# A change to a kernel

A Trainium2 kernel in raw Bass. Each change is traced through the code before it is run; then its result is given, and at the end why.

## The inputs

From the reference program:

~~~python
D_MODEL = 1024
BATCH = 1
SEQ = 1024
DEPTH = 2
N_MIXERS = 4
BLOCK = 128
CONV_K = 4
ROPE_THETA = 10000.0
EPS = 1e-6
LN_EPS = 1e-5
DEEPNORM_ALPHA = (2 * DEPTH) ** 0.25
DEEPNORM_BETA = (8 * DEPTH) ** -0.25
GDN_HEADS = 8
GDN_DK = 128
GDN_DV = 128
GDN_CHUNK = 64
GDN_QK = GDN_HEADS * GDN_DK
GDN_V = GDN_HEADS * GDN_DV
GDN_CONV = 2 * GDN_QK + GDN_V
GDN_IN = GDN_CONV + GDN_V + 2 * GDN_HEADS
SWA_HEADS = 16
SWA_KV_HEADS = 2
SWA_HD = 64
SWA_WINDOW = 128
SWA_Q = SWA_HEADS * SWA_HD
SWA_KV = SWA_KV_HEADS * SWA_HD
SWA_IN = SWA_Q + 2 * SWA_KV + SWA_Q
FOX_HEADS = 16
FOX_HD = 64
FOX_W = FOX_HEADS * FOX_HD
FOX_IN = 4 * FOX_W + FOX_HEADS
MLSTM_HEADS = 8
MLSTM_DQK = 64
MLSTM_DV = 128
MLSTM_CHUNK = 64
MLSTM_QKW = MLSTM_HEADS * MLSTM_DQK
MLSTM_V = MLSTM_HEADS * MLSTM_DV
MLSTM_IN = 2 * MLSTM_QKW + 3 * MLSTM_V + 2 * MLSTM_HEADS
kernel_name = "hybrid_interleaved_gdn_swa_fox_mlstm"
~~~

The reference program's inputs, by name, type and shape:

~~~text
x: float32 [1, 1024, 1024]
a_w_in: float32 [1, 1024, 4112]
a_conv: float32 [1, 4, 3072]
a_a_log: float32 [1, 8]
a_dt_bias: float32 [1, 8]
a_norm_g: float32 [1, 128]
a_w_out: float32 [1, 1024, 1024]
b_w_in: float32 [1, 1024, 2304]
b_sinks: float32 [1, 16]
b_w_out: float32 [1, 1024, 1024]
c_w_in: float32 [0, 1024, 4112]
c_f_bias: float32 [0, 16]
c_q_norm: float32 [0, 64]
c_k_norm: float32 [0, 64]
c_w_out: float32 [0, 1024, 1024]
d_w_in: float32 [0, 1024, 4112]
d_conv: float32 [0, 4, 1024]
d_gate_bias: float32 [0, 16]
d_norm_g: float32 [0, 128]
d_w_out: float32 [0, 1024, 1024]
ln_g: float32 [2, 1024]
ln_b: float32 [2, 1024]
~~~

## The kernel

This version passes the check below. Parts that the changes do not touch are left out, as marked.

~~~python
from contextlib import ExitStack
import numpy as np
import concourse.bass as bass
from concourse import mybir
F32 = mybir.dt.float32
F32R = mybir.dt.float32r
I32 = mybir.dt.int32
ALU = mybir.AluOpType
ACT = mybir.ActivationFunctionType
P = 128
SEQ = 1024
DM = 1024
NT = SEQ // P
NK = DM // P
HALF = 512
ALPHA = float(4 ** 0.25)
# ... lines 17 to 26 left out
SH = 16
HD = 64
# ... lines 29 to 31 left out
UNITS = SH // 4 * NT
# ... lines 33 to 38 left out
GROUP_BANKS = [2, 3, 6, 7, 5, 6, 7, 4, 0, 1, 2, 3] + [5 + n % 3 for n in range(NK)]
BAND = 5
WIDE = 32 * BAND
GATE_BANK, VALUE_BANK = 0, 5
PAIRS = UNITS // 2
# ... lines 44 to 49 left out
AT_PE = {"TQ": [0.574],
# ... lines 51 to 53 left out
          "L": [2.324, 2.35, 2.393, 2.413],
          "S": [2.415, 2.437, 2.458, 2.483, 2.503, 2.53, 2.548, 2.578, 2.602, 2.625, 2.651, 2.671, 2.693, 2.716,
                2.74, 2.764, 2.788, 2.813, 2.834, 2.856, 2.879, 2.907, 2.926, 2.947]}
AT_ACT = {"TQ": [0.5875],
# ... lines 58 to 60 left out
          "L": [2.32, 2.285, 2.406, 2.582],
# ... lines 62 to 65 left out
AT_DVE = {"TK": [0.9413],
# ... lines 67 to 70 left out
          "L": [2.343, 2.346, 2.462, 2.439],
# ... lines 72 to 87 left out
GATE_SPLIT = 10
FIRST_LOGITS, FIRST_MAXIMA, FIRST_EXPONENTIALS = (14, 16), (15, 17), (16, 18)
REFILL_AT = 8
OUT_BANKS = (0, 2, 4, 0, 2, 0, 2, 0)
EARLY, EARLY_OUT = (3, 3), (3, 3)
OUT_SLOT = ((0, 1, 2, 0, 1, 0, 1, 3), (0, 1, 0, 1, 0, 1, 0, 1))
def unit(v):
    k = v // 2
    return k, (k + v + 1) % 2, k // NT, k % NT
def place(k, x):
    return 2 * k + (k + x + 1) % 2
def last_rows_bank(k):
    return 4 if k >= PAIRS - 2 else 1 + 2 * (k % 2)
APPLIED = [8 * c + 2 * j + b for c in range(2) for b in range(2) for j in range(4)]
APPLY_AT = {4: (0, 2), 5: (4,), 6: (6,), 8: (1, 3), 9: (5, 7), 12: (8, 10), 13: (12,), 14: (14,)}
ZG_SLOT = (0, 1, 2, 3, 4, 0, 2, 2, 4, 3, 0, 2, 1, 4, 5, 5)
def gate_before(g):
    earlier = [m for m in range(g) if ZG_SLOT[m] == ZG_SLOT[g]]
    return APPLIED.index(earlier[-1]) + 1 if earlier else 0
def last_use(i, k):
# ... lines 108 to 113 stand in the diff
    return range(WR, SLICES) if n == REFILL_AT else ()
def slices_after(n):
    return {2: (4, 5), 3: (6, 7), 4: (8,)}.get(n, ())
def is_value(n):
    return n < KV_GROUPS and n % 2 == 1
def rope_of(n):
    return n // 2 if n < KV_GROUPS else n - 2
def tile_of(n):
    return (n - KV_GROUPS) // 2, n % 2
def plan(at, lag):
    events = []
    for g in range(2 * TILES):
        t0 = GROUP * g
        for q in range(0, GROUP, STEP):
            events.append((t0 + q, 0, ("mm", g, q)))
        end = t0 + GROUP - 0.5
        events.append((end, 1, ("end", g, 0)))
        if g % 2 == 0 and g // 2 + 1 < TILES:
            events.append((t0 + 6.6, 1, ("weights", g // 2 + 1, 0)))
            events.append((t0 + 6.8, 1, ("low", g // 2 + 1, 0)))
# ... lines 134 to 141 left out
    for h in range(-1, GH):
        for kind, places in at.items():
            for i, place in enumerate(places):
# ... lines 145 to 152 left out
class Link:
    def __init__(self, eng, sem):
        self.eng, self.sem, self.n = eng, sem, 0
    def next(self, ins):
        ins.then_inc(self.sem, 1)
        self.n += 1
    def wait(self):
        self.eng.wait_ge(self.sem, self.n)
def hybrid_trunk(nc, x, a_w_in, a_conv, a_a_log, a_dt_bias, a_norm_g, a_w_out, b_w_in, b_sinks, b_w_out,
# ... lines 162 to 166 left out
    gc_rows = nc.dram_tensor("gc_rows", [16, HALF], F32).ap()
# ... lines 168 to 172 left out
    with ctx:
# ... lines 174 to 179 left out
        ps = ctx.enter_context(nc.psum_tensor("ps", [P, 8, HALF], F32))
# ... lines 181 to 185 left out
        st = ExitStack()
# ... lines 187 to 201 left out
        gt = o_flat[:, HALF:SEQ].rearrange("p (a h c) -> p a h c", a=8, h=GH)
# ... lines 203 to 207 left out
        conv = [tok[:, 6, HALF * i:HALF * (i + 1)] for i in range(2)]
# ... lines 209 to 223 left out
        xs = sbuf(st, "xs", [P, 2, HALF + CONV_K - 1])
        th = sbuf(st, "th", [P, HALF])
# ... lines 226 to 230 left out
        low_rows = [tok[:, 5, 0:HALF], qT[2][:, 0:HALF]]
        low_cols = [tok[:, 5, HALF:SEQ], qT[2][:, HALF:SEQ]]
# ... lines 233 to 235 left out
        st = ExitStack()
# ... lines 237 to 243 left out
        raw_at = 4 * (NK + 2 * (NK - 1)) * DM + 512
        stp = ExitStack()
        ws_hi = sbuf(stp, "ws_hi", [P, WR, HALF], F32R)
        ws_lo = sbuf(stp, "ws_lo", [P, WR, HALF], F32R)
# ... lines 248 to 252 left out
        swapped = sbuf(stp, "swapped", [P, 2, HALF])
        vv = sbuf(stp, "vv", [P, NT, P])
# ... lines 255 to 257 left out
        sbuf(late, "beside_late", [P, (2 * WR - 2) * HALF])
        swapped_late = sbuf(late, "swapped_late", [P, HALF])
# ... lines 260 to 265 left out
        zt = sbuf(stz, "zt", [P, HALF])
# ... lines 267 to 271 left out
        room1 = sbuf(stz, "room1", [P, (raw_at - 512 - 12 * DM - taken[0]) // 4])
        zg = sbuf(stz, "zg", [P, 6, HALF])
# ... lines 274 to 286 left out
        st = ExitStack()
        lng = sbuf(st, "lng", [P, DM])
        lnb = sbuf(st, "lnb", [P, DM])
        xres = sbuf(st, "xres", [P, 2, DM])
        yr = sbuf(st, "yr", [P, 2, DM])
        kv_hi = sbuf(st, "kv_hi", [P, NK, 2 * P], F32R)
        wo_hi, wo_lo = [None] * NK, [None] * NK
        for k in range(1, 5):
            wo_hi[k] = sbuf(st, f"wo_hi{k}", [P, DM], F32R)
        early = ExitStack()
        wo_early = sbuf(early, "wo_early", [P, DM])
        early.close()
        taken[0] -= 4 * DM
        wo_hi[5] = sbuf(st, "wo_hi5", [P, DM], F32R)
        for k in range(1, 3):
            wo_lo[k] = sbuf(st, f"wo_lo{k}", [P, DM], F32R)
        for k in range(6, NK):
            wo_hi[k] = sbuf(st, f"wo_hi{k}", [P, DM], F32R)
        for k in range(3, NK):
            wo_lo[k] = sbuf(st, f"wo_lo{k}", [P, DM], F32R)
        stats = sbuf(st, "stats", [P, 2, 2, 6])
        mv = sbuf(st, "mv", [P, 2, 4])
        third = ExitStack()
        beside = sbuf(third, "beside", [P, 96])
        wo_third = sbuf(third, "wo_third", [P, DM])
        third.close()
        taken[0] -= 4 * (96 + DM)
        again = ExitStack()
        beside_again = sbuf(again, "beside_again", [P, 96])
        wo_lo_first = sbuf(again, "wo_lo_first", [P, DM], F32R)
        again.close()
        taken[0] -= 4 * (96 + DM)
        ws_raw = sbuf(st, "ws_raw", [P, 2, HALF])
        gap = sbuf(st, "gap", [P, (spare_at - taken[0]) // 4])
        wo_raw = sbuf(st, "wo_raw", [P, 2, DM])
        wo_hi[0] = sbuf(st, "wo_hi0", [P, DM], F32R)
        wo_lo[0] = sbuf(st, "wo_lo0", [P, DM], F32R)
# ... lines 324 to 403 left out
        L = []
        for i in range(2):
            L.append({n: sem(f"l{i}_{n}") for n in
                      ("ohi", "olo", "wohi", "wolo", "y", "params", "yev", "st", "sqrt", "dve", "ln")})
            if i == 0:
                L[i].update({n: sem(f"l{i}_{n}") for n in ("xtr", "xhi", "xlo")})
                L[i]["x"] = [sem(f"l{i}_x{j}") for j in range(2)]
            else:
                L[i]["o"] = [sem(f"l{i}_o{j}") for j in range(2)]
            L[i]["wr"] = [sem(f"l{i}_wr{j}") for j in range(max(OUT_SLOT[i]) + 1)]
        q_c = sem("q_const")
        q_small = sem("q_small")
# ... lines 416 to 442 left out
        s_norm = sem("s_norm")
# ... lines 444 to 469 left out
        def _(sp):
# ... lines 471 to 513 left out
            def out_stage(i):
                s = L[i]
# ... lines 516 to 522 left out
                        sp.wait_ge(z_group, 2 * (NK - 1))
                    j = OUT_SLOT[i][k]
                    if j in OUT_SLOT[i][:k]:
                        sp.wait_ge(s["wolo"], last_use(i, k) + 1)
                    elif i == 0 and j == 3:
                        sp.wait_ge(s_gated, 2 * GH)
                    sp.dma_start(out_raw[i][j], w_out[i][k * P:(k + 1) * P, :]).then_inc(s["wr"][j], 16)
                sp.wait_ge(s["olo"], NK)
                sp.dma_start(lng[:, :], ln_g[i].partition_broadcast(P)).then_inc(s["params"], 16)
                sp.dma_start(lnb[:, :], ln_b[i].partition_broadcast(P)).then_inc(s["params"], 16)
                for t in range(NT):
                    if i == 0:
                        if t >= 2:
                            sp.wait_ge(s["yev"], 2 * (t - 1))
                        sp.dma_start(xres[:, t % 2, :], x[0, t * P:(t + 1) * P, :]).then_inc(s["x"][t % 2], 16)
                        if t == 3 or t == NT - 1:
                            b = t // 4
                            if b:
                                sp.wait_ge(q_kvlo, 1)
                            else:
                                sp.wait_ge(s_gated, 2 * GH)
# ... lines 544 to 553 stand in the diff
            sp.dma_start(vv[:, :, 0:HD], rope_cos.rearrange("(t p) d -> p t d", p=P)).then_inc(q_small, 16)
            sp.dma_start(vv[:, :, HD:P], rope_sin.rearrange("(t p) d -> p t d", p=P)).then_inc(q_small, 16)
            sp.dma_start(sinks[:, :], b_sinks[0].partition_broadcast(P)).then_inc(q_small, 16)
            sp.wait_ge(q_kvlo, 2)
            for n in range(SLICES):
                if n >= 2:
                    sp.wait_ge(q_lo, n - 1)
                bl, k = n // NK, n % NK
                sp.dma_start(ws_raw[:, n % 2, :], wb[k * P:(k + 1) * P, HALF * bl:HALF * (bl + 1)])\
                  .then_inc(q_raw[n % 2], 16)
            sp.wait_ge(q_val, 2)
            sp.dma_start(v_rows_out.rearrange("t p d -> p t d"), vv[:, :, :]).then_inc(s_vd, 16)
            for j in range(NK):
                if j == 2:
                    sp.wait_ge(s_vd, 16)
                    sp.wait_ge(q_group, QK_GROUPS)
                    for a in range(4):
                        sp.dma_start(v_rows[32 * a:32 * a + 32, :, :],
                                     v_rows_out.rearrange("t (b i) d -> i (t b) d", b=4)).then_inc(s_vr, 16)
                if j:
                    sp.wait_ge(z_los, j)
# ... lines 575 to 581 stand in the diff
            steps.next(pool.memset(ident[:, :], 0.0))
            steps.next(pool.memset(tri, 1.0))
            steps.next(pool.memset(w_raw[:, :, 16:P], 0.0))
            steps.next(pool.memset(xs[:, 0, 0:CONV_K - 1], 0.0))
            steps.wait()
            steps.next(pool.affine_select(out=ident[:, :], in_=ident[:, :], compare_op=ALU.not_equal, fill=1.0,
                                          base=0, pattern=[[-1, P]], channel_multiplier=1))
            steps.next(pool.affine_select(out=tri, in_=tri, compare_op=ALU.is_ge, fill=0.0,
                                          base=0, pattern=[[1, P]], channel_multiplier=-1))
            for q in range(8):
                steps.next(pool.memset(xT[q // 4][:, 2 * (q % 4):2 * (q % 4) + 2, :], 0.0))
            inner = Link(pool, s_pool)
            def mask_decay(h):
                pool.wait_ge(s_gcb, 16 * (h + 1))
                pool.affine_select(out=decay[:, :, :], in_=decay[:, :, :], compare_op=ALU.is_ge, fill=NEG,
                                   base=0, pattern=[[0, NT], [1, P]], channel_multiplier=-1).then_inc(s_mask, 1)
            def scale_values(h):
                pool.wait_ge(s_rk, h + 1)
                pool.wait_ge(s_vin, 64 * (h + 1))
                pool.tensor_tensor(v_tok[h % 2][:, :, :, :], v_tok[h % 2][:, :, :, :],
                                   sc["rk"][:, h, :].unsqueeze(1).unsqueeze(3).broadcast_to([P, 4, NT, 32]), ALU.mult)\
                    .then_inc(s_vs, 1)
            def scale_output(h):
                pool.wait_ge(s_orec, h + 1)
                pool.tensor_tensor(o_tok[:, :, :], o_tok[:, :, :],
                                   sc["aq"][:, h, :].unsqueeze(2).broadcast_to([P, NT, P]), ALU.mult)\
# ... lines 608 to 610 left out
            for h in range(GH):
# ... lines 612 to 614 left out
                inner.wait()
                for g in range(4):
                    inner.next(pool.memset(flat[32 * g:32 * g + 32, g:256:36], 1.0))
                inner.wait()
                pool.wait_ge(s_pb, 64 * (h + 1))
                for m in range(31):
                    w, rows = 31 - m, m // 4 + 1
                    part = rank1[:, 0:rows * w].rearrange("p (a b) -> p a b", a=rows)
                    inner.next(pool.tensor_tensor(part, inverse[:, 0:rows, m:m + 1].broadcast_to([P, rows, w]),
                                                  blocks[:, m:m + 1, m + 1:32].broadcast_to([P, rows, w]), ALU.mult))
                    inner.wait()
                    last = pool.tensor_tensor(inverse[:, 0:rows, m + 1:32], inverse[:, 0:rows, m + 1:32], part, ALU.add)
                    if m < 30:
                        inner.next(last)
                        inner.wait()
# ... lines 630 to 637 left out
            pool.wait_ge(L[0]["xlo"], 2 * NT)
            steps = Link(pool, q_c)
            steps.next(pool.memset(kd[:, :, 0:P], 0.0))
            steps.next(pool.memset(corner[:, :, :], 0.0))
            steps.wait()
            steps.next(pool.affine_select(out=corner[:, 0, :], in_=corner[:, 0, :], compare_op=ALU.is_gt, fill=NEG,
                                          base=0, pattern=[[1, P]], channel_multiplier=-1))
            steps.next(pool.affine_select(out=corner[:, 1, :], in_=corner[:, 1, :], compare_op=ALU.is_ge, fill=NEG,
                                          base=0, pattern=[[-1, P]], channel_multiplier=1))
            steps.next(pool.memset(first_band[:, :], 0.0))
            steps.wait()
            for a in range(4):
                rows = slice(32 * a, 32 * a + 32)
                steps.next(pool.tensor_copy(edges[rows, :, :], corner[rows, :, rows]))
                steps.wait()
                steps.next(pool.tensor_copy(first_band[rows, WIDE - 32:WIDE], corner[rows, 1, rows]))
                steps.wait()
                steps.next(pool.memset(first_band[rows, 0:P - 32 * a], NEG))
                steps.wait()
            pool.wait_ge(z_his, 1)
            pool.wait_ge(q_lo, SLICES)
            pool.tensor_tensor(z_lo[0][:, :, :], z_raw[:, :, :], z_hi[0][:, :, :].bitcast(F32), ALU.subtract)\
                .then_inc(z_los, 1)
            def low_gate(j):
                pool.wait_ge(z_his, j + 1)
                if j >= 2:
                    pool.wait_ge(z_group, 2 * (j - 1))
                pool.tensor_tensor(z_lo[j % 2][:, :, :], z_raw[:, :, :], z_hi[j % 2][:, :, :].bitcast(F32),
                                   ALU.subtract).then_inc(z_los, 1)
            for v in range(UNITS):
                k, x, c, n = unit(v)
                probs = logit[k % 2][x][:, :, 0:WIDE]
                pool.wait_ge(s_rden, v + 1)
                pool.tensor_tensor(probs, probs, sm["rden"][:, k % 2, x, :].unsqueeze(2).broadcast_to([P, 4, WIDE]),
# ... lines 672 to 677 stand in the diff
            def project_input_gates(b, k0):
                for k in range(k0, k0 + NK // 2):
                    for j in range(2):
                        mm = pe.matmul(ps[:, INPUT_GATE_BANKS[b], :], w_hi[1][:, k, :],
                                       (act_hi, act_lo)[j][:, k, HALF * b:HALF * (b + 1)],
                                       start=(k == 0 and j == 0), stop=(k == NK - 1 and j == 1))
                if k0:
                    mm.then_inc(s_gates, 1)
            def project(g, q):
                w, b = g // 2, g % 2
                if q == 0:
                    pe.wait_ge(s_whi, w + 2)
                    pe.wait_ge(s_wlo, w + 2)
                    if g == 1:
                        pe.wait_ge(s_gev, 1)
                    elif g >= 2:
                        bank_free(pe, g - 2)
                for i in range(q, q + STEP):
                    k, j = i // PASSES, i % PASSES
                    lhs = (w_hi, w_hi, w_lo)[j][w % 2]
                    rhs = (act_hi, act_lo, act_hi)[j]
                    mm = pe.matmul(ps[:, g % 2, :], lhs[:, k, :], rhs[:, k, HALF * b:HALF * (b + 1)],
# ... lines 700 to 767 left out
            def turn(src, banks, done):
                for i in range(2):
# ... lines 770 to 772 left out
                    mm.then_inc(done, 1)
            def scores(h, pair):
# ... lines 775 to 784 left out
                for i in range(2):
                    cut = slice((2 * pair + i) * P, (2 * pair + i + 1) * P)
                    at = 2 * P * i
                    pe.matmul(ps[:, SCORE_BANKS[pair], at:at + P], kT[h % 3][:, cut], kT[h % 3][:, cut],
                              start=True, stop=True)
                    mm = pe.matmul(ps[:, SCORE_BANKS[pair], at + P:at + 2 * P], kT[h % 3][:, cut], qT[h % 3][:, cut],
                                   start=True, stop=True)
                mm.then_inc(s_kk, 1)
            def level(h, i):
# ... lines 794 to 807 left out
                for c in range(NT):
# ... lines 809 to 820 left out
                    elif i == 2:
                        at = 64 - 64 * (c % 2)
                        mm = pe.matmul(ps[at:at + 64, 5, 64 * c:64 * c + 64], n[0:64, c, 64:128],
                                       xr[h][0:64, c, 0:64], start=True, stop=True)
                    else:
                        at = 64 * (c % 2)
                        mm = pe.matmul(ps[at:at + 64, 6, 64 * c:64 * c + 64], uT[h][64:128, c, 0:64],
                                       x[64:128, c, 64:128], start=True, stop=True)
                mm.then_inc(s_lv, 1)
            def with_state(h, c):
                if c == 0:
                    return
                cut = slice(c * P, (c + 1) * P)
                pe.wait_ge(s_state, 7 * h + c)
                pe.matmul(ps[:, 2, 0:P], kT[h % 3][:, cut], state[:, :], start=True, stop=True).then_inc(s_ks, 1)
                pe.matmul(ps[:, 4, P:2 * P], qT[h % 3][:, cut], state[:, :], start=True, stop=True).then_inc(s_qs, 1)
# ... lines 837 to 853 left out
                    pe.matmul(ps[:, 4, 0:P], k_dec[h % 2][:, c, :], v_new[:, :], start=True, stop=True)\
                      .then_inc(s_su, 1)
                pe.matmul(ps[:, 3, P:2 * P], aT[h % 2][:, c, :], v_new[:, :], start=True, stop=True)\
                  .then_inc(s_av, 1)
            def transpose_out(h):
                pe.wait_ge(s_oscaled, h + 1)
                pe.wait_ge(s_m, NT * min(h + 3, GH))
                if h:
                    pe.wait_ge(s_otev, 2 * h)
                for b in range(2):
                    for c in range(4):
                        mm = pe.transpose(ps[:, (7, 5)[b], c * P:(c + 1) * P], o_tok[:, 4 * b + c, :], ident[:, :])
                    mm.then_inc(s_ot, 1)
            def out_step(i, t, k):
                for half in range(2):
                    for j in range(PASSES):
                        lhs = (act_hi, act_hi, act_lo)[j]
                        rhs = wo[i][j % 2][k]
                        mm = pe.matmul(ps[:, OUT_BANKS[t] + half, :], lhs[:, k, t * P:(t + 1) * P],
                                       rhs[:, HALF * half:HALF * (half + 1)],
                                       start=(k == 0 and j == 0), stop=(k == NK - 1 and j == PASSES - 1))
# ... lines 875 to 889 stand in the diff
                if i == 0 and k == 0:
                    pe.wait_ge(s_o, NT * GH)
                    out_step(0, 1, 0)
                    pe.wait_ge(s_zt, 2 * GH)
                    out_step(0, 0, 0)
                    return
                out_step(i, 0, k)
                out_step(i, 1, k)
            for kind, a, b in PE_PLAN:
                if kind == "mm" and GROUP * a + b >= FIRST:
                    project(a, b)
                elif kind == "TQ":
                    turn_q(a)
                elif kind == "TK":
                    turn_k(a)
                elif kind == "OT":
                    transpose_out(a)
                elif kind == "M":
                    scores(a, b)
                elif kind == "L":
# ... lines 910 to 916 left out
            def project_step(n, k):
                bank = ps[:, GROUP_BANKS[n], :]
                if n < KV_GROUPS:
                    b = n // 2
                    cols = slice(P * (n % 2), P * (n % 2 + 1))
                    hi, lo = kv_hi[:, k, cols], kv_lo[:, k, cols]
                else:
                    tile, b = tile_of(n)
                    sl = (NK * (tile // 4) + k) % WR
                    cols = slice(P * (tile % 4), P * (tile % 4 + 1))
                    hi, lo = ws_hi[:, sl, cols], ws_lo[:, sl, cols]
                if k == 0:
                    if n == 0:
                        pe.wait_ge(L[0]["yev"], 2 * (NT - 1))
                        pe.wait_ge(q_kvlo, 2)
                        pe.wait_ge(L[0]["xlo"], NT)
                    elif n == 2:
                        pe.wait_ge(L[0]["xlo"], 2 * NT)
# ... lines 935 to 946 left out
                for j in range(PASSES):
                    lhs = (hi, hi, lo)[j]
                    rhs = (act_hi, act_lo, act_hi)[j]
                    mm = pe.matmul(bank, lhs, rhs[:, k, HALF * b:HALF * (b + 1)],
                                   start=(k == 0 and j == 0), stop=(k == NK - 1 and j == PASSES - 1))
                return mm
            def turn_tables():
                pe.wait_ge(q_small, 48)
                pe.wait_ge(L[0]["yev"], 2 * NT)
# ... lines 956 to 962 left out
            def out_stage(i):
                s = L[i]
                def turn(t):
                    pe.wait_ge(s["ln"], t + 1)
                    for b in range(2):
# ... lines 968 to 970 left out
                        elif n >= 2:
                            pe.wait_ge(s["yev"], 6)
# ... lines 973 to 986 left out
                for t in range(2 + i, NT):
                    if before[t] is not None:
                        pe.wait_ge(s["yev"], 2 * (before[t] + 1))
# ... lines 990 to 1010 left out
            def logits(v):
# ... lines 1012 to 1016 left out
                for b in range(2):
                    for a in range(4):
                        at = n * P + 32 * a
                        for e in range(2):
                            r = 64 * e
                            mm = pe.matmul(ps[32 * a:32 * a + 32, 1 + 2 * x + e, 256 * b:256 * b + WIDE],
                                           bT[r:r + 64, 4 * c + 2 * b + x, at:at + 32], kd[r:r + 64, c, at:at + WIDE],
# ... lines 1024 to 1046 left out
            def project_gate(g, third):
# ... lines 1048 to 1052 left out
                for i in range(8 * third, 8 * third + 8):
                    k, q = i // PASSES, i % PASSES
                    lhs = (z_hi, z_hi, z_lo)[q][j % 2]
                    rhs = (act_hi, act_lo, act_hi)[q]
                    mm = pe.matmul(ps[:, GATE_BANK, :], lhs[:, k, :], rhs[:, k, HALF * b:HALF * (b + 1)],
# ... lines 1058 to 1062 left out
            def values(k):
                c, n = k // NT, k % NT
                pe.wait_ge(s_pt, 2 * k + 2)
                pe.wait_ge(s_e, 2 * k + 3 if k < PAIRS - 2 else UNITS)
# ... lines 1067 to 1070 left out
                for i in range(BAND):
                    for a in range(4):
# ... lines 1073 to 1075 left out
                        bank = last_rows_bank(k) if a == 3 else VALUE_BANK + a
                        for e in range(2):
                            mm = pe.matmul(ps[64 * e:64 * e + 64, bank, 0:P],
# ... lines 1079 to 1095 left out
            pe.wait_ge(L[1]["olo"], 1)
            pe.wait_ge(L[1]["wolo"], 1)
# ... lines 1098 to 1105 left out
        def _(act):
# ... lines 1107 to 1137 left out
            def gates_out(b):
                act.wait_ge(s_gates, b + 1)
                act.activation(gates[:, HALF * b:HALF * (b + 1)], ps[0:32, INPUT_GATE_BANKS[b], :], ACT.Copy)\
                   .then_inc(s_gev, 1)
            def evacuate(g):
# ... lines 1143 to 1154 left out
                if b:
                    act.wait_ge(s_evac, g)
                    act.activation(xs[:, 1, 0:CONV_K - 1], xs[:, 0, HALF:HALF + CONV_K - 1], ACT.Copy)\
# ... lines 1158 to 1179 left out
            own.wait()
# ... lines 1181 to 1189 left out
            def sums(h, bank, out_sum, ready, done):
                for i in range(2):
                    act.wait_ge(ready, 2 * h + i + 1)
                    for c in range(4 * i, 4 * i + 4):
                        cut = ps[:, bank[i], (c - 4 * i) * P:(c - 4 * i + 1) * P]
                        act.activation(cut, cut, ACT.Square, accum_out=sc[out_sum][:, h, c:c + 1]).then_inc(done, 1)
# ... lines 1196 to 1201 left out
            def high_out(i, k):
# ... lines 1203 to 1213 left out
                act.activation(act_hi[:, k, :], (tok, bT)[i][:, k, :], ACT.Copy).then_inc(L[i]["ohi"], 1)
            def high_wo(i, k):
                act.wait_ge(L[i]["wr"][OUT_SLOT[i][k]], 16 * OUT_SLOT[i][:k + 1].count(OUT_SLOT[i][k]))
# ... lines 1217 to 1220 left out
                elif k == 2 and i == 1:
                    act.wait_ge(s_s, UNITS)
                elif k == 3 and i == 1:
                    act.wait_ge(s_pv, PAIRS)
                act.activation(wo[i][0][k][:, :], out_raw[i][OUT_SLOT[i][k]], ACT.Copy).then_inc(L[i]["wohi"], 1)
            for kind, a, b in ACT_PLAN:
# ... lines 1227 to 1252 left out
                elif kind == "OT":
                    for q in range(2):
                        act.wait_ge(s_ot, 2 * h + q + 1)
                        act.activation(tok[:, h, HALF * q:HALF * (q + 1)], ps[:, (7, 5)[q], :], ACT.Copy)\
# ... lines 1257 to 1262 left out
                elif kind == "L" and b == 0:
# ... lines 1264 to 1267 left out
                elif kind == "L" and b == 2:
                    act.wait_ge(s_lv, 4 * r + 3)
                    for odd in range(2):
                        at = 64 - 64 * odd
                        copied = act.activation(uT[r][64:128, odd:NT:2, :],
                                                ps[at:at + 64, 5, :].rearrange("p (c j) -> p c j", c=NT)[:, odd:NT:2, :],
# ... lines 1274 to 1285 left out
            def out_stage(i):
                s = L[i]
# ... lines 1288 to 1301 left out
                for t in range(NT):
# ... lines 1303 to 1307 left out
                    act.activation(mv[:, t % 2, 3:4], mv[:, t % 2, 2:3], ACT.Sqrt).then_inc(s["sqrt"], 1)
# ... lines 1309 to 1345 left out
            def cosines(b):
                act.wait_ge(q_ttr, 1)
                for e in range(2):
                    ins = act.activation(cosr[64 * e:64 * e + 64, HALF * b:HALF * (b + 1)], ps[0:64, b, :], ACT.Copy)
                ins.then_inc(q_cos, 1)
            def keys_twice(b):
                act.wait_ge(q_rope, b + 1)
                keys = slice(P + HALF * b, P + HALF * (b + 1))
# ... lines 1354 to 1418 left out
        def _(dve):
            own = Link(dve, s_dve)
            def low(w):
                dve.wait_ge(s_whi, w + 2)
                dve.tensor_tensor(w_lo[w % 2][:, :, :], w_raw[:, :, :], w_hi[w % 2][:, :, :].bitcast(F32),
                                  ALU.subtract).then_inc(s_wlo, 1)
            for n in range(2 * NT):
                if n == 2:
                    dve.wait_ge(s_whi, 1)
                    dve.tensor_tensor(w_hi[1][:, :, 16:32], w_raw[:, :, 0:16], w_hi[1][:, :, 0:16].bitcast(F32),
                                      ALU.subtract).then_inc(s_wlo, 1)
# ... lines 1430 to 1433 left out
                cut = (slice(None), slice(4 * b, 4 * b + 4), slice(t * P, (t + 1) * P))
                dve.tensor_tensor(act_lo[cut], ps[:, 4 + n % 4, :].rearrange("p (k q) -> p k q", k=4),
                                  act_hi[cut].bitcast(F32), ALU.subtract).then_inc(s_xlo, 1)
            dve.wait_ge(s_ctr, 1)
            dve.tensor_scalar(convw[:, :, :], ps[:, 2, 0:CONV_K * QKV_TILES].rearrange("p (k w) -> p k w", k=CONV_K),
                              0.5, None, ALU.mult).then_inc(s_cw, 1)
            dve.wait_ge(s_crow, 64)
            own.next(dve.tensor_scalar(norm_g[:, :], norm_g[:, :], 0.5, None, ALU.mult))
            def piece(g, k):
                w, b = g // 2, g % 2
                if g >= QKV_GROUPS:
                    zacc = xs[:, b, CONV_K - 1:]
                    z = g - QKV_GROUPS
                    if k == 0:
# ... lines 1448 to 1451 left out
                        dve.scalar_tensor_tensor(zacc, th[:, :], 1.0, ps[:, b, :], ALU.add, ALU.mult).then_inc(s_zt, 1)
                    else:
                        dve.wait_ge(s_zt, z + 1)
                        dve.wait_ge(s_otev, 2 * (z // 2) + 2)
                        dst = tok[:, z // 2, HALF * b:HALF * (b + 1)]
                        dve.scalar_tensor_tensor(dst, zacc, norm_g[:, 0:1], dst, ALU.mult, ALU.mult)\
# ... lines 1458 to 1461 left out
                if k < CONV_K - 1:
# ... lines 1463 to 1466 left out
                    else:
                        own.wait()
                    ins = dve.scalar_tensor_tensor(conv[b], xs[:, b, k:k + HALF], convw[:, k, tile:tile + 1], conv[b],
                                                   ALU.mult, ALU.add)
# ... lines 1471 to 1474 left out
                else:
# ... lines 1476 to 1485 left out
                    dve.scalar_tensor_tensor(dst[:, HALF * b:HALF * (b + 1)], th[:, :], 1.0, conv[b],
                                             ALU.add, ALU.mult).then_inc(s_silu, 1)
# ... lines 1488 to 1492 left out
            own.next(dve.tensor_tensor(gt[:, 1], lg[:, GH:2 * GH, :],
                                       bias2[:, 0, :].unsqueeze(2).broadcast_to([P, GH, NT]), ALU.add))
            own.next(dve.tensor_scalar(gt[:, 0], lg[:, 0:GH, :], -1.0, None, ALU.mult))
            own.wait()
            own.next(dve.tensor_tensor(gt[:, 1], gt[:, 1], lg[:, 3 * GH:4 * GH, :], ALU.add))
            own.next(dve.tensor_tensor(gt[:, 0], gt[:, 0], lg[:, 2 * GH:3 * GH, :], ALU.subtract))
            own.wait()
            dve.tensor_scalar(gt[:, 0], gt[:, 0], 80.0, None, ALU.min).then_inc(s_gd, 1)
            own.wait()
            own.next(dve.tensor_scalar(gt[:, 2], gt[:, 1], -1.0, None, ALU.mult))
            own.wait()
# ... lines 1504 to 1506 left out
            own.next(dve.scalar_tensor_tensor(gt[:, 2], gt[:, 1], 0.0, gt[:, 6], ALU.max, ALU.add))
            own.next(dve.tensor_scalar(gt[:, 7], gt[:, 4], 1.0, None, ALU.add))
            own.wait()
            dve.scalar_tensor_tensor(sc["g"][:, :, :], gt[:, 2], -1.0,
                                     bias2[:, 1, :].unsqueeze(2).broadcast_to([P, GH, NT]), ALU.mult, ALU.mult)\
# ... lines 1512 to 1521 left out
            dve.tensor_tensor(gt[:, 1], gt[:, 0], sc["gc"][:, :, :], ALU.subtract).then_inc(s_gd, 1)
            piece(1, CONV_K - 1)
            dve.wait_ge(s_ga, 6)
            dve.tensor_scalar(sc["ngc"][:, :, :], sc["gc"][:, :, :], -1.0, None, ALU.mult).then_inc(s_gr, 1)
            own.next(dve.tensor_scalar(sc["nexp"][:, :, :], sc["exp"][:, :, :], -1.0, None, ALU.mult))
            dve.wait_ge(s_gc, 2)
            dve.tensor_copy(o_tok[0:64, 0, :], ps[0:64, 3, 384:512]).then_inc(s_gr, 1)
            def scalars(h):
                dve.wait_ge(s_sk, NT * (h + 1))
                dve.tensor_scalar(sc["rk"][:, h, :], sc["ssk"][:, h, :], EPS, None, ALU.add).then_inc(s_ak, 1)
                dve.wait_ge(s_ak, h + 1)
                own.next(dve.tensor_scalar(sc["ssk"][:, h, :], sc["ssk"][:, h, :], EPS, None, ALU.add))
                own.wait()
                own.next(dve.reciprocal(sc["ssk"][:, h, :], sc["ssk"][:, h, :]))
                own.wait()
                own.next(dve.tensor_tensor(sc["cj"][:, h, :], sc["ssk"][:, h, :], sc["beta"][:, h, :], ALU.mult))
                own.wait()
                own.next(dve.tensor_scalar(sc["ncj"][:, h, :], sc["cj"][:, h, :], -1.0, None, ALU.mult))
            def matrices(h, pair):
                dve.wait_ge(s_dt, NT * h + 2 * pair + 2)
                dve.wait_ge(s_kk, NT // 2 * h + pair + 1)
                if pair == 0:
                    own.wait()
                both = ps[:, SCORE_BANKS[pair], :].rearrange("p (c a j) -> p c a j", c=2, a=2)
                for i in range(2):
                    c = 2 * pair + i
                    own.next(dve.scalar_tensor_tensor(nT[h % 2][:, c, :], both[:, i, 0, :], sc["ncj"][:, h, c:c + 1],
                                                      decay[:, c, :], ALU.mult, ALU.mult))
                cut = slice(2 * pair, 2 * pair + 2)
                dve.tensor_tensor(aT[h % 2][:, cut, :], both[:, :, 1, :], decay[:, cut, :], ALU.mult).then_inc(s_m, 2)
            def low_out(i, k):
                dve.wait_ge(L[i]["ohi"], k + 1)
                dve.tensor_tensor(act_lo[:, k, :], (tok, bT)[i][:, k, :], act_hi[:, k, :].bitcast(F32), ALU.subtract)\
                   .then_inc(L[i]["olo"], 1)
            def low_wo(i, k):
                dve.wait_ge(L[i]["wohi"], k + 1)
# ... lines 1558 to 1561 left out
                elif i == 1 and k == 1:
                    dve.wait_ge(s_pt, UNITS)
# ... lines 1564 to 1567 left out
                dve.tensor_tensor(wo[i][1][k][:, :], out_raw[i][OUT_SLOT[i][k]], wo[i][0][k][:, :].bitcast(F32),
                                  ALU.subtract)\
                   .then_inc(L[i]["wolo"], 1)
            for kind, a, b in DVE_PLAN:
# ... lines 1572 to 1581 left out
                elif kind == "TK":
                    if h >= 2:
                        dve.wait_ge(s_av, NT * (h - 1))
                    for i in range(2):
                        dve.wait_ge(s_tk, 2 * h + i + 1)
                        dve.tensor_tensor(k_dec[h % 2][:, 4 * i:4 * i + 4, :],
                                          ps[:, 6 + i, :].rearrange("p (c q) -> p c q", c=4),
                                          sc["kdec"][:, h, 4 * i:4 * i + 4].unsqueeze(2).broadcast_to([P, 4, P]),
                                          ALU.mult).then_inc(s_kd, 1)
# ... lines 1591 to 1600 left out
                elif kind == "AQ":
                    dve.wait_ge(s_sq, NT * (h + 1))
                    own.next(dve.tensor_scalar(sc["aq"][:, h, :], sc["ssq"][:, h, :], EPS, P * EPS,
                                               ALU.add, ALU.mult))
                elif kind == "R" and h >= 0:
                    dve.wait_ge(s_sso, NT * (h + 1))
                    own.wait()
                    dve.scalar_tensor_tensor(sc["sso"][:, h, :], sc["sso"][:, h, :], 1.0 / P,
                                             sc["aq"][:, h, :], ALU.mult, ALU.add).then_inc(s_of, 1)
# ... lines 1610 to 1622 left out
                elif kind == "L" and b == 1:
# ... lines 1624 to 1629 left out
                elif kind == "L" and b == 3:
                    dve.wait_ge(s_lv, 4 * r + 4)
                    for odd in range(2):
                        at = 64 * odd
                        copied = dve.tensor_copy(xT[r % 2][0:64, odd:NT:2, 64:128],
                                                 ps[at:at + 64, 6, :].rearrange("p (c j) -> p c j", c=NT)[:, odd:NT:2, :])
                    copied.then_inc(s_xl, 1)
                elif kind == "RE" and b >= 1:
# ... lines 1638 to 1640 left out
                    dve.scalar_tensor_tensor(resid[:, :].rearrange("p (a i) -> p a i", a=4),
                                             ps[:, 2, 0:P].rearrange("p (a i) -> p a i", a=4), sc["nexp"][:, r, b:b + 1],
                                             v_tok[r % 2][:, :, b, :], ALU.mult, ALU.add).then_inc(s_resid, 1)
                elif kind == "ST" and b < NT - 1:
# ... lines 1645 to 1647 left out
                    else:
                        dve.wait_ge(s_state, 7 * r + b)
                        dve.scalar_tensor_tensor(state[:, :], state[:, :], sc["elast"][:, r, b:b + 1],
                                                 ps[:, 4, 0:P], ALU.mult, ALU.add).then_inc(s_state, 1)
                elif kind == "OA":
# ... lines 1653 to 1657 left out
                    else:
                        dve.wait_ge(s_oq, 7 * r + b)
                        dve.tensor_tensor(o_tok[:, b, :], ps[:, 3, P:2 * P], q_state[:, :], ALU.add)\
                           .then_inc(s_o, 1)
            def apply_gate(g):
                j, b = g // 2, g % 2
                done = NT * (j // 4) + 4 * b + 4
                dve.wait_ge(s_ob, done)
                dve.wait_ge(s_ob3, done)
                dve.wait_ge(z_t, g + 1)
                half = slice(HALF * b, HALF * (b + 1))
                dve.tensor_tensor(bT[:, j, half], zg[:, ZG_SLOT[g], :], bT[:, j, half], ALU.mult).then_inc(s_bg, 1)
            def out_stage(i):
                s = L[i]
# ... lines 1672 to 1681 left out
                def low_x(t):
                    for b in range(2):
                        n = 2 * t + b
                        dve.wait_ge(s["xhi"], n + 1)
                        cut = (slice(None), slice(4 * b, 4 * b + 4), slice(t * P, (t + 1) * P))
                        dve.tensor_tensor(act_lo[cut], ps[:, 4 + (n + 2) % 4, :].rearrange("p (k q) -> p k q", k=4),
                                          act_hi[cut].bitcast(F32), ALU.subtract).then_inc(s["xlo"], 1)
                dve.wait_ge(s["params"], 32)
                for t in range(NT):
                    if i == 0 and t in (5, 7):
                        b = t // 2 - 2
                        dve.wait_ge(q_kvhi, b + 1)
                        dve.wait_ge(s["wolo"], NK)
                        dve.tensor_tensor(kv_lo[:, 4 * b:4 * b + 4, :], kv_raw[:, :, :],
                                          kv_hi[:, 4 * b:4 * b + 4, :].bitcast(F32), ALU.subtract).then_inc(q_kvlo, 1)
                    q = t % 2
                    dve.wait_ge(s["y"], t + 1)
                    if i == 0:
                        dve.wait_ge(s["x"][q], 16 * (t // 2 + 1))
                    elif t >= 2:
                        dve.wait_ge(s["o"][q], 16 * (t // 2))
# ... lines 1703 to 1722 stand in the diff
                    dve.wait_ge(s["sqrt"], t + 1)
                    own.next(dve.reciprocal(mv[:, q, 3:4], mv[:, q, 3:4]))
                    own.wait()
                    for cut in cuts:
                        dve.scalar_tensor_tensor(dst[:, cut], yr[:, q, cut], mv[:, q, 3:4], lnb[:, cut],
                                                 ALU.mult, ALU.add).then_inc(s["ln"], 1)
                    if i == 0 and t >= 1:
                        low_x(t - 1)
                if i == 0:
                    low_x(NT - 1)
            out_stage(0)
            own = Link(dve, q_dve)
            def low_slice(n):
                dve.wait_ge(q_hi, n + 1)
                dve.tensor_tensor(ws_lo[:, n % WR, :], ws_raw[:, n % 2, :], ws_hi[:, n % WR, :].bitcast(F32),
                                  ALU.subtract).then_inc(q_lo, 1)
            def biased(v):
                k, x, c, n = unit(v)
                dve.wait_ge(s_s, v + 1)
                keys = unit_logits(x)
                if n:
                    ends = keys[:, :, 0:WIDE].rearrange("p h (c i) -> p h c i", i=32)[:, :, 0:BAND:BAND - 1, :]
                    own.next(dve.tensor_tensor(ends, ends, edges[:, :, :].unsqueeze(1).broadcast_to([P, 4, 2, 32]),
                                               ALU.add))
                else:
                    own.next(dve.tensor_copy(keys[:, :, WIDE].rearrange("p (e b) -> p e b", e=2),
                                             sinks[:, 8 * c:8 * c + 8].rearrange("p (b x e) -> p x e b", b=2, x=2)[:, x]))
                    own.next(dve.tensor_tensor(keys[:, :, 0:WIDE], keys[:, :, 0:WIDE],
                                               first_band[:, :].unsqueeze(1).broadcast_to([P, 4, WIDE]), ALU.add))
                own.wait()
# ... lines 1753 to 1758 left out
            def turned(v):
                k, x, c, n = unit(v)
                dve.wait_ge(s_norm, v + 1)
# ... lines 1762 to 1765 left out
            def branch(k):
                c, n = k // NT, k % NT
                dve.wait_ge(s_pv, k + 1)
                dve.tensor_scalar(bT[:, 4 * c:4 * c + 4, n * P:(n + 1) * P]
                                  .rearrange("p t (a q) -> p a t q", a=4)[:, 0:3],
                                  ps[:, VALUE_BANK:VALUE_BANK + 3, 0:P].rearrange("p a (t q) -> p a t q", t=4), 0.5, None,
                                  ALU.mult).then_inc(s_ob, 1)
            def gate(g):
# ... lines 1774 to 1776 left out
                dve.scalar_tensor_tensor(zg[:, ZG_SLOT[g], :], zt[:, :], 1.0, ps[:, GATE_BANK, :],
                                         ALU.add, ALU.mult).then_inc(z_t, 1)
            def rotate(n):
# ... lines 1780 to 1782 left out
                if n < KV_GROUPS:
                    b = n // 2
                    cut = slice(HALF * b, HALF * (b + 1))
                    keys = slice(P + HALF * b, P + HALF * (b + 1))
                    for c in range(KVH):
                        rows = slice(64 * c, 64 * c + 64)
                        own.next(dve.tensor_tensor(kd[rows, c, keys], ps[rows, GROUP_BANKS[n], :], cosr[rows, cut],
                                                   ALU.mult))
                    own.next(dve.tensor_tensor(other, other, sinr[:, cut], ALU.mult))
                    own.wait()
                    for c in range(KVH):
                        rows = slice(64 * c, 64 * c + 64)
                        ins = dve.tensor_tensor(kd[rows, c, keys], kd[rows, c, keys], other[rows], ALU.add)
                    ins.then_inc(q_rope, 1)
                else:
                    tile, b = tile_of(n)
                    cut = slice(HALF * b, HALF * (b + 1))
                    own.next(dve.scalar_tensor_tensor(bT[:, tile, cut], ps[:, GROUP_BANKS[n], :], SCALE, cosr[:, cut],
                                                      ALU.mult, ALU.mult))
                    own.next(dve.tensor_tensor(other, other, sinr[:, cut], ALU.mult))
                    own.wait()
                    dve.tensor_tensor(bT[:, tile, cut], bT[:, tile, cut], other, ALU.add).then_inc(q_rope, 1)
            def sines(b):
                dve.wait_ge(q_ttr, 1)
                for e in range(2):
                    own.next(dve.tensor_copy(sinr[64 * e:64 * e + 64, HALF * b:HALF * (b + 1)], ps[64:128, b, :]))
            sines(0)
            for n in range(QK_GROUPS):
# ... lines 1811 to 1817 left out
                if not is_value(n):
                    if n < KV_GROUPS:
                        dve.wait_ge(q_cos, n // 2 + 1)
                    if n in (0, 2):
                        own.wait()
# ... lines 1823 to 1841 left out
            biased(UNITS - 2)
            low_wo(1, 0)
            biased(UNITS - 1)
            turned(UNITS - 4)
            inverted(UNITS - 2)
            turned(UNITS - 3)
            branch(PAIRS - 3)
            inverted(UNITS - 1)
            low_out(1, 0)
            gate(PAIRS - 1)
            turned(UNITS - 2)
            branch(PAIRS - 2)
            turned(UNITS - 1)
# ... lines 1855 to 1863 left out
def rope_tables():
    half = HD // 2
    inv = np.float32(10000.0) ** (-np.arange(half, dtype=np.float32) / np.float32(half))
# ... lines 1867 to 1870 left out
def kernel(**inputs):
# ... lines 1872 to 1880 left out
    args.append(nc.dram_tensor("out_0", (1, SEQ, DM), F32, kind="ExternalOutput").ap())
# ... lines 1882 to 1884 left out
~~~

## The check

Each version is built for the chip and then run in the instruction-level simulator with its race detector on. The run must end, and the outputs must be finite and agree with the reference within bounds. A version can fail by a data race, a semaphore race, a deadlock, NaN or inf, wrong values, a read of memory that it has not written, or a refusal by the build. The simulator fills memory that was never written with NaN and refuses most reads of bytes that still belong to an earlier tile. The race detector takes semaphore waits and drains, with what follows from them, as order. Queue order serves between TensorE's matmuls and transposes, except in the row-tile case below; on another engine it does not order a compute instruction's write after an earlier compute instruction's read, whatever the distance. It also counts as data races, when nothing orders them, two engines on one PSUM bank and 32-partition quadrant, reads included; two matmuls from different row tiles of one tiling mode into one bank and quadrant; and two Pool instructions in which different Q7 cores both read or both write the same 16 partitions, the cores being counted from each operand's start partition. A wait on an engine's compute instruction covers its earlier compute instructions. Most reads of SBUF or PSUM bytes last written under another tensor's name are refused, padding included.

## Change 1, to the kernel above

~~~diff
--- before.py
+++ after.py
@@ -108,6 +108,9 @@
     return max(m for m in range(k) if OUT_SLOT[i][m] == OUT_SLOT[i][k])
 def last_tile(i, t):
     return i == 1 and t == NT - 1
+LAST_GROUPS = ((0, 0, HALF), (1, 0, HALF // 2), (0, 0, HALF // 2))
+LAST_CUTS = (slice(0, 416), slice(416, 832), slice(832, DM))
+LAST_STEPS = 5 * (NT - 1) + 4 + 1 + 2 + 1
 def slices_before(n):
     if n < 2:
         return (2 * n, 2 * n + 1)
@@ -544,10 +547,11 @@
                             sp.dma_start(kv_raw[:, :, :], wb_tiles[:, 4 * b:4 * b + 4, DM:DM + 2 * P])\
                               .then_inc(q_kvraw, 16)
                     else:
-                        parts = 2 if last_tile(i, t) else 1
-                        for n in range(parts):
-                            cut = slice(DM // parts * n, DM // parts * (n + 1))
-                            sp.wait_ge(s["ln"], t + n + 1)
+                        for n, cut in enumerate(LAST_CUTS if last_tile(i, t) else (slice(0, DM),)):
+                            if n == 2:
+                                sp.wait_ge(s_norm, UNITS + 1)
+                            else:
+                                sp.wait_ge(s["ln"], t + n + 1)
                             sp.dma_start(out[0, t * P:(t + 1) * P, cut], yr[:, t % 2, cut]).then_inc(s["o"][t % 2], 16)
             out_stage(0)
             sp.wait_ge(L[0]["y"], NT + 1)
@@ -575,7 +579,7 @@
                 sp.dma_start(z_raw[:, :, :], wb_tiles[:, :, SWA_Z0 + P * j:SWA_Z0 + P * (j + 1)]).then_inc(z_rawd, 16)
             out_stage(1)
             for j in range(2):
-                sp.wait_ge(L[1]["o"][j], 16 * (NT // 2 + j))
+                sp.wait_ge(L[1]["o"][j], 16 * (NT // 2 + 2 * j))
         @block.gpsimd
         def _(pool):
             steps = Link(pool, s_const)
@@ -672,6 +676,16 @@
                                    ALU.mult).then_inc(s_norm, 1)
                 if v % 4 == 0 and v // 4 + 1 < NK:
                     low_gate(v // 4 + 1)
+            cut, q = LAST_CUTS[2], (NT - 1) % 2
+            pool.wait_ge(L[1]["st"], NT)
+            steps.next(pool.tensor_scalar(yr[:, q, cut], yr[:, q, cut], mv[:, q, 0:1], None, ALU.subtract))
+            steps.wait()
+            steps.next(pool.tensor_tensor(yr[:, q, cut], yr[:, q, cut], lng[:, cut], ALU.mult))
+            steps.wait()
+            pool.wait_ge(L[1]["dve"], LAST_STEPS)
+            steps.next(pool.tensor_scalar(yr[:, q, cut], yr[:, q, cut], mv[:, q, 3:4], None, ALU.mult))
+            steps.wait()
+            pool.tensor_tensor(yr[:, q, cut], yr[:, q, cut], lnb[:, cut], ALU.add).then_inc(s_norm, 1)
         @block.tensor
         def _(pe):
             pe.wait_ge(s_const, 6)
@@ -875,15 +889,19 @@
                 if k == NK - 1:
                     mm.then_inc(L[i]["y"], 1)
             def out_last(i):
-                for half in range(2):
+                done = 0
+                for n, (bank, at, wide) in enumerate(LAST_GROUPS):
+                    if n == 2:
+                        pe.wait_ge(L[i]["yev"], 2 * (NT - 1) + 1)
                     for k in range(NK):
                         for j in range(PASSES):
                             lhs = (act_hi, act_hi, act_lo)[j]
                             rhs = wo[i][j % 2][k]
-                            mm = pe.matmul(ps[:, OUT_BANKS[NT - 1] + half, :], lhs[:, k, (NT - 1) * P:NT * P],
-                                           rhs[:, HALF * half:HALF * (half + 1)],
+                            mm = pe.matmul(ps[:, bank, at:at + wide], lhs[:, k, (NT - 1) * P:NT * P],
+                                           rhs[:, done:done + wide],
                                            start=(k == 0 and j == 0), stop=(k == NK - 1 and j == PASSES - 1))
                     mm.then_inc(L[i]["y"], 1)
+                    done += wide
             def out_pair(i, k):
                 pe.wait_ge(L[i]["olo"], k + 1)
                 pe.wait_ge(L[i]["wolo"], k + 1)
@@ -1703,20 +1721,34 @@
                     if t:
                         dve.wait_ge(s["ln"], t)
                     x_old = xres[:, q, :] if i == 0 else tok[:, t, :]
-                    for half in range(2):
-                        cut = slice(HALF * half, HALF * (half + 1))
-                        if t == NT - 1 and half:
-                            dve.wait_ge(s["y"], NT + 1)
-                        dve.scalar_tensor_tensor(yr[:, q, cut], x_old[:, cut], ALPHA, ps[:, OUT_BANKS[t] + half, :],
-                                                 ALU.mult, ALU.add).then_inc(s["yev"], 1)
-                        dve.wait_ge(s["yev"], 2 * t + half + 1)
-                        own.next(dve.bn_stats(stats[:, q, half, :], yr[:, q, cut]))
+                    if last_tile(i, t):
+                        done = 0
+                        for n, (bank, at, wide) in enumerate(LAST_GROUPS):
+                            cut = slice(done, done + wide)
+                            dve.wait_ge(s["y"], NT + n)
+                            dve.scalar_tensor_tensor(yr[:, q, cut], x_old[:, cut], ALPHA, ps[:, bank, at:at + wide],
+                                                     ALU.mult, ALU.add).then_inc(s["yev"], 1)
+                            dve.wait_ge(s["yev"], 2 * t + n + 1)
+                            for c in range(done // 256, (done + wide) // 256):
+                                own.next(dve.bn_stats(stats[:, c // 2, c % 2, :], yr[:, q, 256 * c:256 * (c + 1)]))
+                            done += wide
+                        groups = stats[:, :, :, :].rearrange("p q a b -> p (q a b)")
+                    else:
+                        for half in range(2):
+                            cut = slice(HALF * half, HALF * (half + 1))
+                            if t == NT - 1 and half:
+                                dve.wait_ge(s["y"], NT + 1)
+                            dve.scalar_tensor_tensor(yr[:, q, cut], x_old[:, cut], ALPHA, ps[:, OUT_BANKS[t] + half, :],
+                                                     ALU.mult, ALU.add).then_inc(s["yev"], 1)
+                            dve.wait_ge(s["yev"], 2 * t + half + 1)
+                            own.next(dve.bn_stats(stats[:, q, half, :], yr[:, q, cut]))
+                        groups = stats[:, q, :, :].rearrange("p a b -> p (a b)")
                     own.wait()
-                    own.next(dve.bn_aggr(mv[:, q, 0:2], stats[:, q, :, :].rearrange("p a b -> p (a b)")))
+                    own.next(dve.bn_aggr(mv[:, q, 0:2], groups))
                     own.wait()
                     dve.tensor_scalar(mv[:, q, 2:3], mv[:, q, 1:2], LN_EPS, None, ALU.add).then_inc(s["st"], 1)
                     dst = tok[:, t, :] if i == 0 else yr[:, q, :]
-                    cuts = [slice(HALF * n, HALF * (n + 1)) for n in range(2)] if last_tile(i, t) else [slice(0, DM)]
+                    cuts = LAST_CUTS[:2] if last_tile(i, t) else [slice(0, DM)]
                     for cut in cuts:
                         own.next(dve.scalar_tensor_tensor(yr[:, q, cut], yr[:, q, cut], mv[:, q, 0:1], lng[:, cut],
                                                           ALU.subtract, ALU.mult))
~~~

### Trace

1. Hunks in order.
   - Constants: LAST_GROUPS, LAST_CUTS, LAST_STEPS.
   - SP output: last tile in three cuts, the third on `s_norm`.
   - SP final wait: `L[1]["o"][1]`.
   - Pool tail: four operations on `yr[:, 1, 832:1024]`, using `mv`, `lng`, `lnb`, q_c, `s_norm`.
   - PE `out_last`: three groups, banks 0, 1, 0, three increments of `y`.
   - DVE: three evacuations and four `bn_stats` for `last_tile(i, t)`, the old two halves otherwise, and cuts 0:416 and 416:832.

2. Output semaphores. Tiles 1, 3 and 5 give `o[1]` 48, and tile 7 gives three more DMAs, so 96. The wait is 16*(4+2)=96. For j=0 it is 64 from four tiles. `ln` ends at 7+2=9, and the waits for n=0 and n=1 are 8 and 9. UNITS is 16//4*8=32, so `s_norm` 33 is the new Pool increment. These counts agree.

3. Does LAST_STEPS name the reciprocal? A normal tile issues two `bn_stats`, one `bn_aggr`, one scaled cut and one reciprocal: 5, times 7 = 35. The last tile issues 2+1+1=4 `bn_stats`, one aggregate, two cuts and one reciprocal: 8. The sum is 43, and LAST_STEPS is 35+4+1+2+1=43. The binding of `own` to `L[1]["dve"]` lies in lines left out; on that binding the count meets the reciprocal exactly.

4. Pool tail inputs. `pool.wait_ge(L[1]["st"], NT)` follows `bn_aggr`, whose `own.wait()` also covers all evacuations and statistics reads. DVE passed `params` 32 before that, so `lng` and `lnb` have landed. Pool's columns 832:1024 are disjoint from DVE's 0:832. Each dependent Pool operation has `steps.wait()` between, which the Trainium skill requires where different Q7 cores might touch the data. All operands are SBUF fp32, so Pool's lack of PSUM access is not at issue. The arithmetic, (y-mean)*lng*rstd+lnb, is the same up to rounding.

5. Earlier users of `yr[:, 1]`: DVE waits `o[1]` 48 before tile 7, covering tile 5's DMA. The third output DMA waits 33, after Pool's final add. That path is ordered.

6. Layer 1 statistics: c=0..3 fill stats slots (0,0), (0,1), (1,0), (1,1). The q=0 half last served tile 6's aggregate, finished before DVE waits `ln` 7. The four slots are contiguous, giving 24 values per partition, four equal groups of 256 elements. This gives the right mean and variance.

7. Layer 1 PSUM. Group 0 puts output columns 0:512 in bank 0, group 1 puts 512:768 in bank 1, group 2 puts 768:1024 in bank 0. Does group 2 overwrite unread sums? PE waits `yev` 2*7+1=15, the increment of DVE's first evacuation. DVE then reads only bank 1 until `y` reaches 10. `start` clears bits over bank 0 only, where no group is open, so layer 1 is sound.

8. Is `out_last` used for layer 0 as well? The calls are in lines left out, so printed counts must decide. A regular tile's step increments `y` once, at k=NK-1 after both halves; eight such tiles give 8. Yet `sp.wait_ge(L[0]["y"], NT + 1)` asks for 9 in layer 0, and the old DVE loop waits `NT + 1` at `t == NT - 1` for either i. The only printed source of a second increment for one tile is old `out_last`: 7+2=9. Since the earlier version completes, layer 0's last tile goes through `out_last(0)`; a hidden extra increment is the only alternative.

9. What DVE reads in layer 0. `last_tile` requires i == 1, so the else branch runs for i=0, t=7. Half 0 reads bank 0 at `y` 8, raising `yev` to 15. Half 1 waits 9 and reads `ps[:, 1, :]`, all 512 columns. New group 1 wrote only 0:256. Columns 256:512 keep tile 5's sums, the previous user through OUT_BANKS[5]=0. Output columns 768:1024 of tile 7 are therefore normalised from another tile's product, finite and wrong. The missing product goes to bank 0 and is not evacuated for layer 0.

10. What else did `y`=9 promise? SP's wait for 9 used to mean that every layer-0 output matmul had ended. It is followed by `sp.dma_start(vv[:, :, 0:HD], ...)`. Now `y` 9 is group 1, with group 2 still to read every `wo` hi/lo tile in columns 768:1024. Group 2 waits only for `yev` 15, and nothing makes SP wait for it.

11. Does `vv` share bytes with those weights? Out-stage offsets: lng, lnb, xres, yr take 24576 bytes and kv_hi 8192, so the weights for k≥1 fill 32768 to 90112. In the following layout `ws_hi` and `ws_lo` come before `vv`. Slices 0..8 are prepared before REFILL_AT, suggesting WR=9: 36864 bytes, plus `swapped` 4096. Thus `vv` starts at or beyond 40960, most likely in the weight area below raw_at=90624. Lines 237 to 243 and 248 to 252 are left out, so the exact offset is not proved, but SP's wait for the last layer-0 matmul has this purpose.

12. Can another chain order this? SP's next waits before `vv` in the printed code come in `out_stage(0)`, tied to `yev` up to 2*(7-1)=12 and to `q_kvlo` 1; none covers group 2. Queue order on PE puts group 2 after group 1 but says nothing of an SP DMA. The DMA write and the matmul reads are thus unordered, whatever the actual timing.

13. PSUM check in layer 0: PE writes bank 0 while DVE reads bank 1, separate banks. `turn_tables` waits `yev` 16 and follows on the same PE queue. This closes for bank collisions.

14. Weighing. The layer-1 tail appears consistent, and the certain damage is in layer 0, where the three-group `out_last` meets a two-half reader. A race between SP's table load and group 2's weight reads should be reported before outputs are compared. If the hidden placement avoids the overlap, wrong values remain. The forecast is a data race, with wrong values second.

Verdict before the run: it fails with a data race (chance of passing: 8 in 100).

### Result

The version failed with a data race.

~~~text
RaceCondition: Single-core race (core 0)
READ(wo_lo0) without proper synchronization with prior op WRITE(vv) that updates q_small to 16, but this READ only waited on q_small >= 0. The prior op is SDMA packets on HWDGE queue of SP (qSPDynamicHW) engines 0,1,2,3,4,5,6,7,8,9,10,11,12,13,14,15 (#209 on engine 0).
Prior Instruction I-345 :  SP DMACopy wait:S[l0_y]>=9 out=[dt.float32@vv_set:[[1024, 128], [128, 8], [1, 64]]] in=[dt.float32@in_rope_cos_set:[[64, 128], [8192, 8], [1, 64]]] queue=qSPDynamicHW mode=Copy oob_is_err=True cce_op=AluOpType.bypass single_packet=False ant_dge_precooked=True  update:S[q_small]+=16
Current Instruction I-5611 :  PE Matmult out=[dt.float32@ps_set:[[4096, 128], [1, 256]]] in=[dt.float32r@wo_lo0_set+768:[[1024, 128], [1, 256]], dt.float32r@act_hi_set+896:[[8192, 128], [1, 128]]] start_tensor_calc=False stop_tensor_calc=False tile_size=(128, 128) tile_position=(0, 0) 
~~~

## Trying a fix

Steps 10 and 12 found this. The READ of `wo_lo0` at column 768, with `act_hi` at 896, is pass 1, k=0 of group 2. SP's WRITE of `vv` waited only for `l0_y` 9, which group 1 now raises. Layer 0 needs its two halves back in `out_last`.

~~~diff
--- before.py
+++ after.py
@@ -891,5 +891,6 @@
             def out_last(i):
                 done = 0
-                for n, (bank, at, wide) in enumerate(LAST_GROUPS):
+                halves = tuple((OUT_BANKS[NT - 1] + half, 0, HALF) for half in range(2))
+                for n, (bank, at, wide) in enumerate(LAST_GROUPS if last_tile(i, NT - 1) else halves):
                     if n == 2:
                         pe.wait_ge(L[i]["yev"], 2 * (NT - 1) + 1)
~~~

Layer 0 again writes banks 0 and 1 in full, matching DVE's two reads, and `y` 9 marks its last output matmul, so SP's load of `vv` follows all weight reads and the wrong columns go too. Layer 1 keeps three groups and the Pool tail. The remaining risk is there, unseen so far: `LAST_STEPS` 43 rests on a left-out binding of `own`, and left-out lines may touch the tail's tensors. The printed counts agree, so a pass is likely. Chance of passing: 86 in 100.

The patched version passed the check.

The run confirms that two full halves in layer 0's `out_last` remove the reported race. It tests `LAST_STEPS` and the Pool tail only together with the rest, and the patched version was not run on a chip. This cures the fault without an added wait: layer 0 has its old groups and counts again, and layer 1 keeps three groups, three cuts and the Pool tail. Layer 0 gives up only the split that its DVE reader never used.

## Why change 1 failed

Bytes may be rewritten only when every earlier use of them is ordered before the write, and a wait for a count gives that order only while the count implies that those uses have ended. The rule comes from the check's race detector and the code. Before the change, `y` 9 stood for the last layer-0 matmul; the Trainium skill's tensor engine page says that matmuls complete in program order. On a chip (not run), a rope table that lands first would spoil only group 2's sums, which nothing reads in layer 0: DVE's read of bank 0 comes before group 2, and `turn_tables` follows it on PE. The outputs would be wrong all the same, through the unwritten columns of bank 1 that step 9 found.

The trace in hindsight. The forecast was right. Step 10 decided it: "`y` 9 is group 1, with group 2 still to read". Step 11 placed the overlap wrongly. It said `vv` is "most likely in the weight area below raw_at=90624", meaning the tiles for k≥1; the message names `wo_lo0`, allocated after `gap`, `wo_raw` and `wo_hi0`. That step rested on left-out offsets and a guess of WR. Step 8 inferred the hidden `out_last(0)` call from the counts; I-5611, a 256-wide layer-0 read at column 768, confirms it. Step 3 leaned on the hidden binding of `own`; the patched version, which keeps `LAST_STEPS` at 43 and passes, supports it. Step 9's second fault, stale columns 256:512 of bank 1 in layer 0, was not reached by the message; the patched version writes the whole bank for layer 0 and does not have it.

To carry over. When a helper shared by two layers gains a matmul group with its own increment, recheck each layer's waits on that semaphore: a constant such as `NT + 1` may have meant "all reads of the weights are done" before their bytes are reused.
